# A change to a kernel

A Trainium2 kernel in raw Bass. Each change is traced through the code before it is run; then its result is given, and at the end why.

## The inputs

From the reference program:

~~~python
D_MODEL = 2048
BATCH = 1
SEQ = 512
DEPTH = 1
ATTN_HEAD_DIM = 128
ATTN_WIDTH = D_MODEL // 2
N_ATTN_HEADS = ATTN_WIDTH // ATTN_HEAD_DIM
POOL_WIDTH = D_MODEL // 4
POOL_WINDOWS = (2, 4, 8, 16)
POOL_GROUP = POOL_WIDTH // len(POOL_WINDOWS)
LRU_WIDTH = D_MODEL // 4
N_LRU_BLOCKS = 4
LRU_BLOCK = LRU_WIDTH // N_LRU_BLOCKS
LRU_C = 8.0
CONV_WIDTH = 4
N_IDX_HEADS = 16
IDX_DIM = 64
TOPK_MAX = 256
QUERY_BLOCK = 128
N_BUCKETS = 32
MAX_DISTANCE = 128
MLP_HIDDEN = 4 * D_MODEL
NORM_EPS = 1e-6
COLUMN_SIZES = (ATTN_WIDTH, ATTN_WIDTH, ATTN_WIDTH, N_IDX_HEADS * IDX_DIM, IDX_DIM,
                N_IDX_HEADS, POOL_WIDTH, LRU_WIDTH, LRU_WIDTH)
IN_WIDTH = 3 * ATTN_WIDTH + N_IDX_HEADS * IDX_DIM + IDX_DIM + N_IDX_HEADS + POOL_WIDTH + 2 * LRU_WIDTH
kernel_name = 'hybrid_dsa_pool_rglru_block'
~~~

The reference program's inputs, by name, type and shape:

~~~text
x: float32 [1, 512, 2048]
c: float32 [1, 2048]
positions: int32 [1, 512]
rel_bias: float32 [32, 8]
w_mod: float32 [1, 2048, 12288]
b_mod: float32 [1, 12288]
g_pre_mix: float32 [1, 2048]
g_post_mix: float32 [1, 2048]
g_pre_mlp: float32 [1, 2048]
g_post_mlp: float32 [1, 2048]
w_in: float32 [1, 2048, 5712]
pool_w: float32 [1, 4, 128, 128]
pool_scale: float32 [1, 512]
conv_w: float32 [1, 4, 512]
conv_b: float32 [1, 512]
gate_r_w: float32 [1, 4, 128, 128]
gate_r_b: float32 [1, 512]
gate_i_w: float32 [1, 4, 128, 128]
gate_i_b: float32 [1, 512]
lru_lambda: float32 [1, 512]
g_attn_out: float32 [1, 1024]
g_pool_out: float32 [1, 512]
g_lru_out: float32 [1, 512]
w_out: float32 [1, 2048, 2048]
w_mlp_up: float32 [1, 2048, 8192]
w_mlp_down: float32 [1, 8192, 2048]
~~~

## The kernel

This version passes the check below. Parts that the changes do not touch are left out, as marked.

~~~python
from contextlib import ExitStack
import numpy as np
import concourse.bass as bass
from concourse import mybir
F32 = mybir.dt.float32
F32R = mybir.dt.float32r
BF16 = mybir.dt.bfloat16
I32 = mybir.dt.int32
ALU = mybir.AluOpType
ACT = mybir.ActivationFunctionType
AXX = mybir.AxisListType.X
P = 128
D = 2048
T = 512
KD = D // P
TT = T // P
HEADS, HD = 8, 128
AW = HEADS * HD
IH, ID = 16, 64
# ... lines 20 to 27 left out
NEG = -1e30
TAKEN = -3e38
C_Q, C_K, C_V, C_QI = 0, AW, 2 * AW, 3 * AW
C_KI = C_QI + IH * ID
C_WI = C_KI + ID
C_POOL = C_WI + IH
# ... lines 34 to 38 left out
SG = KD // KS
G_KW, G_QI, G_LRU, G_GATE, G_POOL, G_K, G_Q, G_V = 0, 1, 3, 4, 5, 6, 8, 10
# ... lines 41 to 44 left out
CHUNK = 1024
STEPS = HIDDEN // CHUNK
HT = CHUNK // P
UPG, DNG = CHUNK // 512, D // 512
DS = HT // KS
STEP_SLABS = UPG * SG + DNG * DS
SHIFT1, SCALE1, GATE1, SHIFT2, SCALE2, GATE2 = range(6)
MOD_ORDER = [SCALE1, SHIFT1, GATE1, SCALE2, SHIFT2, GATE2]
# ... lines 53 to 72 stand in the diff
    + [("out0", "AD"), ("out1", "AD"), ("out2", "AD"), ("mod5", "D"), ("out3", "AD")]
)
STAGE = {name: n for n, (name, _) in enumerate(STAGES)}
TURN_HALF = (len(STAGES) + 1) % 2
GROUP_OF = {"s0": 1, "s1": 1} | {f"g{g}": g for g in range(2, PROJ_GROUPS)} | {f"out{d}": PROJ_GROUPS + d for d in range(TT)}
CONV_DONE, U_ARG, SCANNED, GELU_ARG, LRU_DONE, POOL_DIFF, SQ_SUMMED = range(1, 8)
BRANCH_SQ = 10
KW = ID + IH
# ... lines 81 to 83 left out
assert BIAS_FIRST + BIAS_BLOCK * MOD_BLOCKS == N_BIAS
TOPK_AT = 56
PROB_SLOTS, BM_SLOTS = 4, 8
S_BANK, SQ_BANK = 4 * (STAGE["out0"] % 2), 4 * ((STAGE["out0"] + 1) % 2)
O_BANK = SQ_BANK + 1
PT_BANK = (S_BANK + 3, SQ_BANK + 3)
LAG_EXP, LAG_NORM, LAG_TURN, LAG_HI, LAG_LO, LAG_PV = 0, 1, 3, 2, 3, 5
TILE_ORDER = ((0,), (1,), (2,), (3,))
EARLY_SPLITS = RING + (KD - 4) // KS + 1
# ... lines 93 to 101 stand in the diff
    return k % 4 == 3
def steps_by_pool(k):
    return sum(pool_makes(n) for n in range(k))
def bucket_starts():
    exact = NBUCKET // 2
    return [b if b < exact else int(np.ceil(exact * (MAXDIST / exact) ** ((b - exact) / (NBUCKET - exact)) - 1e-9))
            for b in range(NBUCKET)]
def columns():
# ... lines 110 to 119 left out
def build(nc, x, x_turned, columns_in, positions, pos_columns, rel_bias, w_mod_first, w_mod, w_in, w_key,
# ... lines 121 to 130 left out
    with ExitStack() as ctx:
        def sb(name, shape, dt):
            return ctx.enter_context(nc.sbuf_tensor(name, shape, dt))
        def sem(name):
            return ctx.enter_context(nc.semaphore(name))
# ... lines 136 to 138 left out
        ident = sb("ident", [P, P], F32)
# ... lines 140 to 146 left out
        pos_k = sb("pos_k", [P, T], F32)
        pos_q = sb("pos_q", [P, TT], F32)
# ... lines 149 to 156 left out
        w_idx = sb("w_idx", [P, TT, IH], F32)
# ... lines 158 to 167 left out
        def at(kb, name, shape, dt):
            with ExitStack() as e:
                if kb:
                    e.enter_context(nc.sbuf_tensor(f"below_{name}", [P, int(kb * 256)], F32))
                return e.enter_context(nc.sbuf_tensor(name, shape, dt))
# ... lines 173 to 191 left out
        score = at(4, "score", [P, TT, T], F32)
        qi_hi = at(84, "qi_hi", [P, IH // 2, T], F32R)
        qi_lo = at(100, "qi_lo", [P, IH // 2, T], F32R)
        ki_hi = [at(116, "ki_hi0", [P, T], F32R), at(0, "ki_hi1", [P, T], F32R)]
        ki_lo = [at(118, "ki_lo0", [P, T], F32R), at(2, "ki_lo1", [P, T], F32R)]
        relu = at(120, "relu", [P, 2, T], F32)
        widx_t = at(148, "widx_t", [P, T], F32)
# ... lines 199 to 238 left out
        def mod_slot(g):
            n = g - MOD_EARLY
# ... lines 241 to 253 left out
        psum = ctx.enter_context(nc.psum_tensor("psum", [P, 8, 512], F32))
        def bank(stage, b):
            return psum[:, 4 * (stage % 2) + b, :]
        raw_landed = [sem(f"raw_landed{i}") for i in range(RING)]
        hi_ready, lo_pool, lo_dve, slab_used = sem("hi_ready"), sem("lo_pool"), sem("lo_dve"), sem("slab_used")
        stage_done, act_freed, dve_freed = sem("stage_done"), sem("act_freed"), sem("dve_freed")
        dve_chain, act_chain, pool_chain = sem("dve_chain"), sem("act_chain"), sem("pool_chain")
        ident_ready, cols_in, pos_in, x_landed = sem("ident_ready"), sem("cols_in"), sem("pos_in"), [sem(f"x_landed{t}") for t in range(TT)]
        mod_landed, mod_step = [sem(f"mod_landed{i}") for i in range(2)], sem("mod_step")
        ring_landed, ring_used = [sem(f"ring_landed{i}") for i in range(4)], sem("ring_used")
        rows_copied, cols_done = sem("rows_copied"), sem("cols_done")
        c_ready, start_done, xsq_ready, xsum_done, xn_ready = sem("c_ready"), sem("start_done"), sem("xsq_ready"), sem("xsum_done"), sem("xn_ready")
        bias_done, bias_copied, key_copied = sem("bias_done"), sem("bias_copied"), sem("key_copied")
        start_ready = sem("start_ready")
        consts, rb_in, blk_ready, reach_ready = sem("consts"), sem("rb_in"), sem("blk_ready"), sem("reach_ready")
        step_dve, step_pool, step_used = sem("step_dve"), sem("step_pool"), sem("step_used")
        bias_stored = [sem(f"bias_stored{i}") for i in range(2)]
        vec_ready, c_tanh, diag_ready = sem("vec_ready"), sem("c_tanh"), sem("diag_ready")
        root_ready, rinv_ready = sem("root_ready"), sem("rinv_ready")
        mul_ready, h_hi_ready, h_ready = sem("mul_ready"), sem("h_hi_ready"), sem("h_ready")
        turned, turned_used = sem("turned"), sem("turned_used")
# ... lines 275 to 280 stand in the diff
        mask_done, gate_col, gate_stored, g_landed = sem("mask_done"), sem("gate_col"), sem("gate_stored"), sem("g_landed")
        bias_landed = [sem(f"bias_landed{i}") for i in range(BM_SLOTS)]
        bm_ready = sem("bm_ready")
        qk_hi, q_lo_ready, k_lo_ready = sem("qk_hi"), sem("q_lo_ready"), sem("k_lo_ready")
        s_done, max_ready, exp_ready, probs_ready, pt_done, pt_hi_ready, pt_lo_ready = (
            sem("s_done"), sem("max_ready"), sem("exp_ready"), sem("probs_ready"), sem("pt_done"),
            sem("pt_hi_ready"), sem("pt_lo_ready"))
        pv_done, o_ready, sq_ready, sq_used = sem("pv_done"), sem("o_ready"), sem("sq_ready"), sem("sq_used")
        mixed_full, mixed_hi, mixed_ready = sem("mixed_full"), sem("mixed_hi"), sem("mixed_ready")
        x_again, x1_ready, x1_stored = [sem(f"x_again{t}") for t in range(TT)], sem("x1_ready"), [sem(f"x1_stored{t}") for t in range(TT)]
        y2_zero, y2_done, y2_squared = sem("y2_zero"), sem("y2_done"), sem("y2_squared")
        up_relu, up_used, u2_ready = sem("up_relu"), sem("up_used"), sem("u2_ready")
        x1_back, final_ready, out_stored = sem("x1_back"), sem("final_ready"), sem("out_stored")
        class Chain:
            def __init__(self, eng, counter):
                self.eng, self.counter, self.n = eng, counter, 0
            def put(self, instruction):
                instruction.then_inc(self.counter, 1)
                self.n += 1
                return self.n
            def wait(self, n=None):
                self.eng.wait_ge(self.counter, self.n if n is None else n)
            def link(self, instruction):
                self.put(instruction)
                self.wait()
        def slab_source(s):
            g, j = divmod(s, SG)
            if s < 2 * SG:
                j, g = divmod(s, 2)
            k = slice(KS * j, KS * j + KS)
            if g == G_KW:
                return w_key[:, k, :], KW
            if g < PROJ_GROUPS:
                col = {G_QI: C_QI, G_QI + 1: C_QI + 512, G_LRU: C_LRU, G_GATE: C_GATE, G_POOL: C_POOL, G_K: C_K,
# ... lines 315 to 324 left out
        def wait_stage(eng, name):
            if name in GROUP_OF:
                eng.wait_ge(slab_used, SG * (GROUP_OF[name] + 1))
            else:
                counted = [k for k, _ in STAGES if k not in GROUP_OF]
                eng.wait_ge(stage_done, counted.index(name) + 1)
# ... lines 331 to 344 left out
        def _(sp):
# ... lines 346 to 350 left out
            def load_mod(g):
                j, k = divmod(g, KD)
                dst, slot, _ = mod_slot(g)
                if g >= MOD_EARLY + 2:
                    sp.wait_ge(mod_step, g - MOD_EARLY - 1)
                else:
                    sp.wait_ge(ring_used, MOD_EARLY)
                m = MOD_ORDER[j] - 2
                sp.dma_start(dst, w_mod_d[:, k, D * m:D * (m + 1)]).then_inc(mod_landed[slot], 16)
            def load_ring(g):
                b, q = divmod(g, 4)
# ... lines 362 to 365 left out
            for t in range(TT):
                sp.dma_start(x_t[:, 4 * t:4 * t + 4, :], x_turned[:, 4 * t:4 * t + 4, :]).then_inc(x_landed[t], 16)
            for b in range(MOD_BLOCKS):
                for q in range(4):
                    load_ring(4 * b + q)
                load_slab(2 * b)
                load_slab(2 * b + 1)
            for s in range(2 * SG - 2, PROJ_SLABS):
# ... lines 374 to 386 stand in the diff
                        sp.dma_start(gates_w[:, k, :, :], w.rearrange("a g c d -> c (a g) d")).then_inc(gates_in, 16)
                if s == 44:
                    sp.wait_ge(gate_col, 1)
                    store_gate(sp, 0)
                if s == 50:
                    sp.dma_start(pool_ws[:], pool_w.rearrange("a g c d -> c (a g) d")).then_inc(pool_in, 16)
            load_slab(PROJ_SLABS + 2)
# ... lines 394 to 399 left out
            for s in range(PROJ_SLABS, MLP0):
# ... lines 401 to 410 left out
                if SG <= k < SG + KD:
                    load_mod(5 * KD + k - SG)
# ... lines 413 to 415 left out
                if k == SG + KD + 1:
                    sp.wait_ge(mod_step, 6 * KD - MOD_EARLY)
                    sp.dma_start(x_in[2][:], x_d[:, 2, :]).then_inc(x_again[2], 16)
            def load_mlp(s, i, local):
                wait_count = MLP0 - PROJ_SLABS - RING + 1 + local
                sp.wait_ge(lo_dve, i * STEP_SLABS + wait_count)
                if local < UPG * SG:
                    g, j = divmod(local, SG)
                    src = w_up_d[:, KS * j:KS * j + KS, bass.ds(i * CHUNK + 512 * g, 512)]
                else:
                    g, j = divmod(local - UPG * SG, DS)
# ... lines 427 to 455 left out
        def _(pool):
# ... lines 457 to 465 left out
            ch.wait()
# ... lines 467 to 473 left out
            ch.wait()
# ... lines 475 to 479 left out
            ch.wait()
# ... lines 481 to 491 left out
            def low(s):
                pool.wait_ge(hi_ready, s + 1)
                n = KW if s < 2 * SG and s % 2 == G_KW else 512
# ... lines 495 to 517 left out
            for it in range(HEADS * TT):
                b = bm[:, it % BM_SLOTS, :]
                pool.wait_ge(bias_landed[it % BM_SLOTS], 16 * (it // BM_SLOTS + 1))
                nc.gpsimd.tensor_tensor(b, b, mask[:, it % TT, :], ALU.add).then_inc(bm_ready, 1)
# ... lines 522 to 535 left out
        def _(pe):
            def begin(n):
                if n >= 2:
                    if freed("A", n - 1):
                        pe.wait_ge(act_freed, freed("A", n - 1))
                    if freed("D", n - 1):
                        pe.wait_ge(dve_freed, freed("D", n - 1))
            def three(o, a_hi, a_lo, b_hi, b_lo, first, last):
                nc.tensor.matmul(o, a_hi, b_hi, start=first, stop=False)
                nc.tensor.matmul(o, a_hi, b_lo, start=False, stop=False)
                return nc.tensor.matmul(o, a_lo, b_hi, start=False, stop=last)
            def weights(slot, j, cols):
                return w_hi[:, slot, j, cols], w_lo[:, slot, j, cols]
            def features_out(stage, slot, j, act, kt, first, last_, tiles=4):
                for b in range(tiles):
                    last = three(bank(stage, b), *weights(slot, j, slice(P * b, P * b + P)),
                                 act[0][:, kt, :], act[1][:, kt, :], first, last_)
                return last
            def tokens_out(stage, slot, j, act, kt, first, last_, tiles=range(TT)):
                for b in tiles:
                    tok = slice(P * b, P * b + P)
# ... lines 557 to 563 stand in the diff
                    wait_lo(pe, s)
                    for k in range(KS):
                        if ready is not None:
                            pe.wait_ge(ready, KS * j + k + 1)
# ... lines 568 to 573 stand in the diff
                pe.wait_ge(mod_step, KD * (j + 1) - MOD_EARLY)
                acc = acc_b if j % 2 else acc_a
                for k in range(KD):
                    last = nc.tensor.matmul(bank(n, 0)[:, k:k + 1], acc[:, P * k:P * k + P], ones[:, 0:1],
                                            start=True, stop=True)
                last.then_inc(stage_done, 1)
            def transposed(o, src, kt):
                for t in range(TT):
# ... lines 582 to 584 left out
            def bias_bank(i):
                o = psum[:, BIAS_BANK[i % 2], :]
                if i >= 2:
                    pe.wait_ge(bias_copied, i - 1)
                for part in range(3):
                    for j in range(4):
                        k = 4 * i + j
                        if part == 0 and pool_makes(k):
                            pe.wait_ge(step_pool, steps_by_pool(k) + 1)
                        elif part == 0:
                            pe.wait_ge(step_dve, k - steps_by_pool(k) + 1)
                        last = nc.tensor.matmul(o[32 * j:32 * j + 32, :], blk_part[:, part, :], steps[:, k % STEP_SLOTS, :],
                                                start=part == 0, stop=part == 2)
                        if part == 2:
# ... lines 599 to 601 left out
            def mod_rows_of(b):
                for q in range(4):
# ... lines 604 to 607 left out
                    for j in range(4):
                        last = nc.tensor.matmul(psum[32 * j:32 * j + 32, MOD_BANK, :], c_pad[:, 4 * q + j, :], mod_ring[:, g % 4, j, :],
                                                start=q == 0, stop=q == 3)
                    last.then_inc(ring_used, 1)
            def mod_columns_of(b):
                pe.wait_ge(rows_copied, b + 1)
                for t in range(4):
                    last = nc.tensor.matmul(psum[:, MOD_BANK, t:t + 1], mod_rows[:, P * t:P * t + P], ones[:, 0:1],
                                            start=True, stop=True)
                last.then_inc(cols_done, 1)
            def first_slabs(b):
                for s, stage, tiles in ((2 * b, STAGE["s0"], 1), (2 * b + 1, STAGE["s1"], 4)):
                    wait_lo(pe, s)
                    for k in range(KS):
                        kt = KS * b + k
                        pe.wait_ge(h_ready, kt + 1)
                        for t in range(tiles):
                            cols = slice(0, KW) if tiles == 1 else slice(P * t, P * t + P)
                            o = psum[0:KW, KI_BANK, :] if tiles == 1 else psum[:, QI_BANK + t, :]
                            last = three(o, *weights(s % RING, k, cols), h_hi[:, kt, :], h_lo[:, kt, :], kt == 0, kt == KD - 1)
                    last.then_inc(slab_used, 1)
            pe.wait_ge(start_ready, 1)
            nc.tensor.matmul(psum[:, BIAS_BANK[0], 0:1], start_row[0:1, :], ones[0:1, 0:1], start=True,
                             stop=True).then_inc(start_done, 1)
            for k in range(KD):
                pe.wait_ge(xsq_ready, k + 1)
                last = nc.tensor.matmul(psum[:, XSUM_BANK, :], ones[:], x_sq[:, k, :], start=k == 0, stop=k == KD - 1)
# ... lines 635 to 639 left out
            for b in range(MOD_BLOCKS):
                i = BIAS_FIRST + BIAS_BLOCK * b
                mod_rows_of(b)
                bias_bank(i)
                bias_bank(i + 1)
                mod_columns_of(b)
                bias_bank(i + 2)
                if b >= 1:
# ... lines 648 to 676 stand in the diff
            pe.wait_ge(branch_dve, CONV_DONE)
            for k, name in enumerate(("rgate", "igate")):
                n = STAGE[name]
                begin(n)
                for b in range(CT):
                    last = nc.tensor.matmul(bank(n, b), gates_w[:, k, b, :], xc[:, b, :], start=True, stop=True)
                last.then_inc(stage_done, 1)
            mod_sum(3)
            group(G_POOL, STAGE["g5"], features_out, h)
            group(G_K, STAGE["g6"], features_out, h)
            group(G_K + 1, STAGE["g7"], features_out, h)
            mod_sum(4)
            group(G_Q, STAGE["g8"], features_out, h)
            group(G_Q + 1, STAGE["g9"], features_out, h)
            n = STAGE["poolmm"]
            begin(n)
            pe.wait_ge(pool_in, 16)
            pe.wait_ge(branch_dve, POOL_DIFF)
            for b in range(CT):
                last = nc.tensor.matmul(bank(n, b), pool_ws[:, b, :], (pool_b, pool_c)[b % 2][:, b, PAD:], start=True,
                                        stop=True)
            last.then_inc(stage_done, 1)
            group(G_V, STAGE["g10"], tokens_out, h)
            n = STAGE["ssq"]
            begin(n)
            pe.wait_ge(branch_dve, SQ_SUMMED)
            for b, sq in enumerate((pool_sq, lru_sq)):
                last = nc.tensor.matmul(bank(n, b), ones[:], sq[:, 0, :], start=True, stop=True)
            last.then_inc(stage_done, 1)
            group(G_V + 1, STAGE["g11"], tokens_out, h)
            pe.wait_ge(act_freed, freed("A", STAGE["ssq"] + 1))
            def scores_of(it):
                hd, t = divmod(it, TT)
# ... lines 710 to 714 left out
                tok = slice(P * t, P * t + P)
                three(psum[:, S_BANK + it % 3, :], q_hi[:, hd % 2, tok], q_lo[:, hd, tok], k_hi[:, hd % 2, :],
                      k_lo[:, hd, :], True, True).then_inc(s_done, 1)
            def transpose_of(it):
                if it == 0:
                    pe.wait_ge(act_freed, freed("A", STAGE["g11"] + 1))
                    pe.wait_ge(dve_freed, freed("D", STAGE["g11"] + 1))
# ... lines 722 to 724 left out
                for k in range(TT):
                    last = nc.tensor.transpose(psum[:, PT_BANK[it % 2], P * k:P * k + P],
                                               probs[:, it % PROB_SLOTS, P * k:P * k + P], ident[:])
                last.then_inc(pt_done, 1)
            def values_of(pair):
                hd, half = divmod(pair, TT // 2)
                if half == 0 and hd >= 2:
                    pe.wait_ge(o_ready, hd - 1)
                pe.wait_ge(pt_lo_ready, 2 * pair + 2)
                cols = slice(HD * hd, HD * hd + HD)
                o = psum[:, O_BANK + hd % 2, 2 * P * half:2 * P * half + 2 * P]
                for k in range(TT):
                    last = three(o, v_hi[:, k, cols], v_lo[:, k, cols], pt_hi[:, pair % 2, k, :], pt_lo[:, pair % 2, k, :],
                                 k == 0, k == TT - 1)
                last.then_inc(pv_done, 1)
            def square_sum(hd):
                pe.wait_ge(sq_ready, hd + 1)
                nc.tensor.matmul(psum[:, SQ_BANK, :], ones[:], attn_sq[:], start=hd == 0, stop=hd == HEADS - 1).then_inc(sq_used, 1)
# ... lines 743 to 757 left out
            for d in range(TT):
                if d < TT - 1:
                    group(PROJ_GROUPS + d, STAGE[f"out{d}"], tokens_out, (m_hi, m_lo),
                          ready=mixed_ready if d == 0 else None, tile=out_tile)
# ... lines 762 to 777 left out
            pe.wait_ge(act_freed, a0)
            pe.wait_ge(dve_freed, d0)
            def turn_x1(kt):
                if kt >= 4:
                    pe.wait_ge(turned_used, kt - 3)
                transposed(psum[:, 4 * TURN_HALF + kt % 4, :], y1, kt).then_inc(turned, 1)
            def mlp_step(i, first_step, stages=UPG + DNG):
                for u in range(stages):
                    if not first_step or u >= UPG:
                        if u < UPG:
                            pe.wait_ge(dve_freed, i * DNG + (d0 - UPG + 1 + u))
                        elif u < 2 * UPG:
                            pe.wait_ge(act_freed, i * UPG + (a0 + 1 + u - UPG))
                        else:
                            pe.wait_ge(dve_freed, i * DNG + (d0 + u - 2 * UPG + 1))
# ... lines 793 to 817 left out
            def last_stage(i):
                u = UPG + DNG - 1
                pe.wait_ge(dve_freed, i * DNG + (d0 + u - 2 * UPG + 1))
# ... lines 821 to 833 left out
        def _(act):
# ... lines 835 to 843 left out
            def done(name):
                wait_stage(act, name)
            def squares(src, dst, col):
                return nc.scalar.activation(dst, src, ACT.Square, accum_out=col)
            def evacuate(name, dst, n, banks):
                done(name)
                for b in banks:
                    ch.put(nc.scalar.activation(dst[:, 4 * n + b, :], bank(STAGE[name], b), ACT.Copy))
                ch.wait()
                act.sem_inc(act_freed, 1)
# ... lines 854 to 871 left out
            nc.scalar.activation(x_root[:], psum[:, XSUM_BANK, :], ACT.Sqrt, bias=eps_c[:], scale=1.0 / D).then_inc(root_ready, 1)
            def bias_store(i):
# ... lines 874 to 876 left out
                nc.scalar.activation(bias_out[:, i % 2, :], psum[:, BIAS_BANK[i % 2], :], ACT.Copy).then_inc(bias_copied, 1)
# ... lines 878 to 883 left out
            for b in range(MOD_BLOCKS):
# ... lines 885 to 888 left out
                nc.scalar.activation(mod_rows[:], psum[:, MOD_BANK, :], ACT.Copy).then_inc(rows_copied, 1)
# ... lines 890 to 899 left out
            def split_to(s, upto):
                while s < upto:
                    split(s)
                    s += 1
                return s
            s = split_to(s, 2 * SG + 3)
            done("s0")
            nc.scalar.activation(ki_hi[0][0:ID, :], psum[0:ID, KI_BANK, :], ACT.Copy).then_inc(act_hi, 1)
            nc.scalar.activation(widx_t[ID:KW, :], psum[ID:KW, KI_BANK, :], ACT.Copy).then_inc(widx_copied, 1)
# ... lines 909 to 939 stand in the diff
            copy_out("g4", lambda b: gate_in[:, b, :])
            act.sem_inc(branch_act, 1)
            for k, (name, dst) in enumerate((("rgate", r_t), ("igate", i_t))):
                done(name)
                for b in range(CT):
                    ch.put(nc.scalar.activation(dst[:, b, :], bank(STAGE[name], b), ACT.Tanh, bias=half_b[:, k, b:b + 1],
                                                scale=0.5))
                ch.wait()
                act.sem_inc(act_freed, 1)
# ... lines 949 to 953 left out
            s = split_to(s, SG * 5 + 5)
# ... lines 955 to 959 left out
            s = split_to(s, SG * 6 + 3)
# ... lines 961 to 966 left out
            s = split_to(s, SG * 7 + 3)
            act.wait_ge(mod_step, MOD_PROJ)
            copy_out("g6", lambda b: k_t[:, b, :])
            s = split_to(s, SG * 8 + 3)
            copy_out("g7", lambda b: k_t[:, 4 + b, :])
            act.wait_ge(dve_freed, freed("D", STAGE["mod4"] + 1))
            s = split_to(s, SG * 9 + 3)
            copy_out("g8", lambda b: q_t[:, b, :], scale=HD ** -0.5)
            s = split_to(s, SG * 10 + 3)
            copy_out("g9", lambda b: q_t[:, 4 + b, :], scale=HD ** -0.5)
            act.wait_ge(mask_done, TT)
            done("poolmm")
            n = STAGE["poolmm"]
            for b in range(CT):
                ch.put(nc.scalar.activation(pool_o[:, b, :], bank(n, b), ACT.Copy, scale=cols("pool_scale")[:, b:b + 1]))
            ch.wait()
            act.sem_inc(act_freed, 1)
# ... lines 984 to 990 left out
            for g in (10, 11):
                s = split_to(s, SG * (g + 1) + 3)
                if g == 10:
                    done("ssq")
                done(f"g{g}")
# ... lines 996 to 998 left out
                for b in range(TT):
                    c0 = 512 * (g - 10)
                    nc.scalar.activation(v_hi[:, b, c0:c0 + 512], bank(STAGE[f"g{g}"], b), ACT.Copy).then_inc(act_hi, 1)
                act.wait_ge(act_hi, 9 + 4 * (g - 9))
                act.sem_inc(act_freed, 1)
                if g == 10:
                    for b in range(2):
                        ch.put(nc.scalar.activation(rnorm[:, b, :], bank(STAGE["ssq"], b), ACT.Sqrt, bias=eps_c[:], scale=1.0 / GW))
                    ch.wait()
                    act.sem_inc(act_freed, 1)
# ... lines 1009 to 1014 left out
            def pt_split(it):
                act.wait_ge(pt_done, it + 1)
                pair, half = divmod(it, 2)
                if pair >= 2:
                    act.wait_ge(pv_done, pair - 1)
                nc.scalar.activation(pt_hi[:, pair % 2, :, P * half:P * half + P],
                                     psum[:, PT_BANK[it % 2], :].rearrange("p (k q) -> p k q", k=TT), ACT.Copy).then_inc(pt_hi_ready, 1)
            def head_out(hd):
                act.wait_ge(pv_done, TT // 2 * (hd + 1))
                nc.scalar.activation(attn[:, hd, :], psum[:, O_BANK + hd % 2, :], ACT.Copy).then_inc(o_ready, 1)
# ... lines 1025 to 1061 left out
            for d in range(TT):
# ... lines 1063 to 1065 left out
                for t in range(TT):
# ... lines 1067 to 1071 left out
                    squares(bank(STAGE[f"out{d}"], t), sq_out[:], stat[:, 3 + d, t:t + 1]).then_inc(out_squared, 1)
# ... lines 1073 to 1079 left out
                act.sem_inc(act_freed, 1)
# ... lines 1081 to 1092 left out
            def up_stage(i, u):
                act.wait_ge(slab_used, i * STEP_SLABS + (MLP0 + SG * (u + 1)))
                for b in range(4):
                    if not isinstance(i, int) or 4 * u + b >= 2:
                        act.wait_ge(up_used, i * HT + (4 * u + b - 1))
                    nc.scalar.activation(u_relu[:, b % 2, :], bank(n0 + u, b), ACT.Relu).then_inc(up_relu, 1)
                act.wait_ge(up_relu, i * HT + (4 * u + 4))
                act.sem_inc(act_freed, 1)
# ... lines 1101 to 1120 left out
        def _(dve):
            ch = Chain(dve, dve_chain)
            V = nc.vector
            def done(name):
                wait_stage(dve, name)
            def free():
                ch.wait()
                dve.sem_inc(dve_freed, 1)
# ... lines 1129 to 1137 left out
            def mod_add(g):
                j, k = divmod(g, KD)
                acc = acc_b if j % 2 else acc_a
                slab, slot, turn = mod_slot(g)
                dve.wait_ge(mod_landed[slot], 16 * (turn + 1))
                if k == 0:
                    if j >= 4:
                        wait_stage(dve, f"mod{j - 2}")
                    if j == 3:
                        for stored in bias_stored:
                            dve.wait_ge(stored, 16 * N_BIAS // 2)
                    V.tensor_scalar(acc[:], slab, c_act[:, k:k + 1], None, ALU.mult).then_inc(mod_step, 1)
                else:
                    dve.wait_ge(mod_step, g - MOD_EARLY)
                    V.scalar_tensor_tensor(acc[:], slab, c_act[:, k:k + 1], acc[:], ALU.mult, ALU.add).then_inc(mod_step, 1)
# ... lines 1153 to 1159 left out
            ch.wait()
# ... lines 1161 to 1166 left out
            ch.wait()
# ... lines 1168 to 1170 left out
            ch.wait()
# ... lines 1172 to 1177 left out
            def bias_steps(i):
                for k in range(4 * i, 4 * i + 3):
                    if k >= STEP_SLOTS:
                        dve.wait_ge(step_used, k - STEP_SLOTS + 1)
                    V.tensor_scalar(steps[:, k % STEP_SLOTS, :], pos_k[:], reach[:, k:k + 1], None, ALU.is_le).then_inc(step_dve, 1)
# ... lines 1183 to 1193 left out
            def mod_columns(b):
# ... lines 1195 to 1198 left out
                V.scalar_tensor_tensor(mul[:, 0, k], mod[:, 0, k], 1.0, cols("g_pre1")[:, k], ALU.add, ALU.mult).then_inc(mul_ready, 1)
# ... lines 1200 to 1214 left out
            def mod_out(j):
                done(f"mod{j}")
                ch.link(V.tensor_tensor(mod[:, j, :], bank(STAGE[f"mod{j}"], 0)[:, 0:KD], cols(f"b_mod{j}"), ALU.add))
                dve.sem_inc(dve_freed, 1)
# ... lines 1219 to 1221 left out
                if j in (0, 3):
                    k = j // 3
                    ch.link(V.scalar_tensor_tensor(mul[:, k, :], mod[:, j, :], 1.0, cols(f"g_pre{k + 1}"), ALU.add, ALU.mult))
                if j in (1, 4):
                    dve.sem_inc(mul_ready, 1)
            def evacuate(name, dst, n, banks):
                done(name)
                for b in banks:
                    ch.put(V.tensor_copy(dst[:, 4 * n + b, :], bank(STAGE[name], b)))
                free()
            def scaled_identity(first, end, at_):
                for t in range(first, end):
                    V.tensor_scalar(diag[:, t, :], ident[:], stat[:, 2, at_ + t:at_ + t + 1], None, ALU.mult).then_inc(diag_ready, 1)
            def h_low(sub, k, src, hi, lo):
                ch.link(V.tensor_scalar(h_full[:, k % 2, :], src, mul[:, sub, k:k + 1], mod[:, (1, 4)[sub], k:k + 1],
                                        ALU.mult, ALU.add))
# ... lines 1238 to 1250 left out
            def beside(s):
                for g in mods_beside(s):
                    mod_add(g)
                if TOPK_AT <= s < TOPK_AT + TT * ROUNDS // 2:
                    for r in (2 * (s - TOPK_AT), 2 * (s - TOPK_AT) + 1):
                        topk_round(*divmod(r, ROUNDS))
            def is_late(t):
                ch.link(V.tensor_scalar(late[:], pos_k[:], pos_q[:, t:t + 1], None, ALU.is_gt))
            def topk_round(t, r):
                ch.link(V.max(top8[:], score[:, t, :]))
                ch.link(V.match_replace(score[:, t, :], top8[:], score[:, t, :], TAKEN))
                if r == ROUNDS - 1:
                    is_late(t)
                    ch.link(V.scalar_tensor_tensor(score[:, t, :], score[:, t, :], TAKEN / 2, late[:], ALU.is_gt, ALU.max))
                    if t == 0:
                        wait_stage(dve, "igate")
                    V.tensor_scalar(mask[:, t, :], score[:, t, :], NEG, None, ALU.mult).then_inc(mask_done, 1)
            def beside_to(s, upto):
                while s < upto:
                    beside(s)
                    s += 1
                return s
            def low(dst, stage, b, hi, signal, n_hi):
                dve.wait_ge(act_hi, n_hi)
                V.tensor_tensor(dst, bank(stage, b), hi.bitcast(F32), ALU.subtract).then_inc(signal, 1)
            s = beside_to(2 * SG, 2 * SG)
            done("s0")
            for k in (0, 1):
                for part in (ki_hi, ki_lo):
                    ch.put(V.memset(part[k][ID * (1 - k):ID * (1 - k) + ID, :].bitcast(F32), 0.0))
            ch.wait()
            dve.wait_ge(act_hi, 1)
            V.tensor_tensor(ki_lo[0][0:ID, :], psum[0:ID, KI_BANK, :], ki_hi[0][0:ID, :].bitcast(F32),
# ... lines 1284 to 1315 stand in the diff
            dve.wait_ge(branch_act, 1)
            taps = cols("conv_w")
            for b in range(CT):
                tap = [taps[:, CT * j + b:CT * j + b + 1] for j in range(4)]
                ch.link(V.tensor_scalar(xc[:, b, :], lru_in[:, b, :], tap[3], cols("conv_b")[:, b:b + 1], ALU.mult, ALU.add))
                for j in (2, 1, 0):
                    w = 3 - j
                    ch.link(V.scalar_tensor_tensor(xc[:, b, w:], lru_in[:, b, :T - w], tap[j], xc[:, b, w:], ALU.mult, ALU.add))
            dve.sem_inc(branch_dve, 1)
            mod_out(2)
            s = beside_to(s, SG * 5 + 3)
            dve.wait_ge(branch_act, 3)
            for b in range(CT):
                ch.put(V.tensor_scalar(r_t[:, b, :], r_t[:, b, :], 1.0, sp_[:, b:b + 1], ALU.add, ALU.mult))
            ch.link(V.scalar_tensor_tensor(xc[:], i_t[:], 1.0, xc[:], ALU.add, ALU.mult))
# ... lines 1331 to 1333 left out
            ch.link(V.scalar_tensor_tensor(xc[:], i_t[:], 1.0, xc[:], ALU.add, ALU.mult))
            dve.wait_ge(branch_act, 5)
            ch.link(V.tensor_tensor(xc[:], xc[:], lru_in[:], ALU.mult))
            for b in range(CT):
                ch.put(V.tensor_tensor_scan(r_t[:, b, :], i_t[:, b, :], xc[:, b, :], 0.0, ALU.mult, ALU.add))
            ch.wait()
            dve.sem_inc(branch_dve, 1)
            s = beside_to(s, SG * 5 + 6)
            dve.wait_ge(branch_act, 6)
            ch.link(V.tensor_scalar(i_t[:], i_t[:], 0.044715, 1.0, ALU.mult, ALU.add))
            ch.link(V.tensor_tensor(i_t[:], i_t[:], gate_in[:], ALU.mult))
            dve.sem_inc(branch_dve, 1)
            s = beside_to(s, SG * 6)
            dve.wait_ge(branch_act, 7)
            ch.link(V.scalar_tensor_tensor(gate_in[:], lru_in[:], 1.0, gate_in[:], ALU.add, ALU.mult))
# ... lines 1349 to 1355 stand in the diff
            dve.wait_ge(branch_act, 8)
            src, dst, w = pool_u, pool_b, 1
            for b in range(CT):
                ch.link(V.tensor_tensor(dst[:, b:, PAD:], src[:, b:, PAD:], src[:, b:, PAD - w:PAD - w + T], ALU.add))
                src, dst, w = dst, (pool_c if dst is pool_b else pool_b), 2 * w
            for b in range(CT):
                win = 2 ** (b + 1)
                o = (pool_b, pool_c)[b % 2]
# ... lines 1364 to 1367 left out
            s = beside_to(s, SG * 8 + 2)
            mod_out(4)
            s = beside_to(s, TOPK_AT + TT * ROUNDS // 2)
            dve.wait_ge(branch_act, BRANCH_SQ)
            for n in (CT // 2, CT // 4):
                for sq in (pool_sq, lru_sq):
                    ch.put(V.tensor_tensor(sq[:, 0:n, :], sq[:, 0:n, :], sq[:, n:2 * n, :], ALU.add))
                ch.wait()
# ... lines 1376 to 1379 left out
            for g in (10, 11):
                done(f"g{g}")
# ... lines 1382 to 1384 left out
                for b in range(TT):
                    c0 = 512 * (g - 10)
                    k = 4 * (g - 10) + b
                    low(v_lo[:, b, c0:c0 + 512], STAGE[f"g{g}"], b, v_hi[:, b, c0:c0 + 512], idx_ready, 10 + k)
                dve.wait_ge(idx_ready, 9 + 4 * (g - 9))
                dve.sem_inc(dve_freed, 1)
                if g == 10:
                    dve.wait_ge(root_ready, 2)
                    for k, (o, g) in enumerate(((pool_o, "g_pool"), (lru_o, "g_lru"))):
                        ch.link(V.reciprocal(rnorm[:, k, :], rnorm[:, k, :]))
                        for b in range(CT):
                            ch.put(V.scalar_tensor_tensor(o[:, b, :], o[:, b, :], cols(g)[:, b:b + 1], rnorm[:, k, :],
                                                          ALU.mult, ALU.mult))
                    ch.wait()
# ... lines 1399 to 1403 left out
            def logits(it):
                hd, t = divmod(it, TT)
# ... lines 1406 to 1410 left out
                V.tensor_tensor_reduce(out=probs[:, j, :], in0=psum[:, S_BANK + it % 3, :], in1=bm[:, it % BM_SLOTS, :], scale=-1.0,
                                       scalar=3e38, op0=ALU.add, op1=ALU.min, accum_out=nmax[:, j:j + 1]).then_inc(max_ready, 1)
# ... lines 1413 to 1417 left out
            def pt_split(it):
                dve.wait_ge(pt_hi_ready, it + 1)
                pair, half = divmod(it, 2)
                q = slice(P * half, P * half + P)
                V.tensor_tensor(pt_lo[:, pair % 2, :, q], psum[:, PT_BANK[it % 2], :].rearrange("p (k q) -> p k q", k=TT),
                                pt_hi[:, pair % 2, :, q].bitcast(F32), ALU.subtract).then_inc(pt_lo_ready, 1)
# ... lines 1424 to 1461 left out
            for d in range(TT):
# ... lines 1463 to 1472 left out
                for t in range(TT):
# ... lines 1474 to 1479 left out
                    if d == TT - 1:
# ... lines 1481 to 1483 left out
                        V.scalar_tensor_tensor(y1[:, t, :], y1[:, t, :], stat[:, 2, t:t + 1], x_in[t][:], ALU.mult,
                                               ALU.add).then_inc(x1_ready, 1)
# ... lines 1486 to 1518 left out
            def add_stage(i, d, last_step=False):
                dve.wait_ge(slab_used, i * STEP_SLABS + (MLP0 + UPG * SG + DS * (d + 1)))
                for t in range(TT):
# ... lines 1522 to 1528 left out
                    else:
                        last = V.tensor_tensor(y, y, bank(n0 + UPG + d, t), ALU.add)
                    if last_step:
                        last.then_inc(y2_done, 1)
                    elif t == TT - 1:
                        last.then_inc(dve_freed, 1)
                if last_step:
                    dve.wait_ge(y2_done, TT * d + TT)
                    dve.sem_inc(dve_freed, 1)
# ... lines 1538 to 1564 left out
            for t in range(TT):
                dve.wait_ge(tile_done, TT - 1 + t + 1)
                y = y2[:, t, 512 * d:512 * d + 512]
                V.tensor_tensor(y, y, bank(n0 + UPG + d, t), ALU.add).then_inc(y2_done, 1)
# ... lines 1569 to 1574 left out
                for half in (slice(0, D // 2), slice(D // 2, D)):
                    V.scalar_tensor_tensor(x1_in[:, t, half], y2[:, t, half], stat[:, 2, t:t + 1], x1_in[:, t, half], ALU.mult,
                                           ALU.add).then_inc(final_ready, 1)
# ... lines 1578 to 1615 left out
~~~

## The check

Each version is built for the chip and then run in the instruction-level simulator with its race detector on. The run must end, and the outputs must be finite and agree with the reference within bounds. A version can fail by a data race, a semaphore race, a deadlock, NaN or inf, wrong values, a read of memory that it has not written, or a refusal by the build. The simulator fills memory that was never written with NaN and refuses most reads of bytes that still belong to an earlier tile.

## Change 1, to the kernel above

~~~diff
--- before.py
+++ after.py
@@ -53,20 +53,18 @@
 MOD_EARLY = 2 * KD
 MOD_BLOCKS = KD // KS
 MOD_PROJ = 3 * KD
-MOD_DOTS = 3 * SG
-MOD_AGAIN = 3 * SG + 3
+MOD_AGAIN = 4 * SG
+MOD_MORE = 3 * SG
 def mods_beside(s):
-    if 2 * SG <= s < 3 * SG:
+    if 2 * SG <= s < 4 * SG:
         i = s - 2 * SG
         first = MOD_EARLY + 3 * (i // 2) + 2 * (i % 2)
         return [first] if i % 2 else [first, first + 1]
-    if MOD_AGAIN <= s < MOD_AGAIN + 2 * KD:
-        return [MOD_EARLY + KD + s - MOD_AGAIN]
+    if MOD_AGAIN <= s < MOD_AGAIN + MOD_MORE:
+        return [MOD_EARLY + MOD_MORE + s - MOD_AGAIN]
     return []
-DOTS_MOD = MOD_EARLY + 3 * SG // 2
 STAGES = (
-    [("s0", "AD"), ("s1", "AD"), ("g2", "AD"), ("widx", "D")]
-    + [(f"dots{n}", "A") for n in range(TT * IH // 4)]
+    [("s0", "AD"), ("s1", "AD"), ("g2", "AD"), ("widx", "")]
     + [("g3", "A"), ("mod2", "D"), ("g4", "A"), ("rgate", "A"), ("igate", "A"), ("mod3", "D"), ("g5", "A"), ("g6", "A"),
        ("g7", "A"), ("mod4", "D"), ("g8", "A"), ("g9", "A"), ("poolmm", "A"), ("g10", "AD"), ("ssq", "A"),
        ("g11", "AD")]
@@ -93,9 +91,16 @@
 assert EARLY_SPLITS <= SG + 3
 def freed(who, n):
     return sum(who in by for _, by in STAGES[:n])
+DOT_PAIRS = TT * IH // 2
+PAIRS_AFTER = (2,) * SG + (3, 3) + (2,) * (SG - 3) + (0,)
+assert sum(PAIRS_AFTER) == DOT_PAIRS and sum(PAIRS_AFTER[:SG]) == DOT_PAIRS // 2
+DOT_BANK = 4
 def dots_of(n):
-    pair, n = divmod(n, 2 * IH)
-    return 2 * pair + n % 2, n // 2
+    return n % TT, n // TT
+def pairs_after(i):
+    return range(sum(PAIRS_AFTER[:i]), sum(PAIRS_AFTER[:i + 1]))
+def dot_bank(k):
+    return DOT_BANK + k % 4
 def out_tile(n):
     return (n + HEADS) % KD
 def pool_makes(k):
@@ -275,6 +280,7 @@
         act_hi = sem("act_hi")
         idx_ready, widx_copied = sem("idx_ready"), sem("widx_copied")
         relu_ready, relu_used, score_done = sem("relu_ready"), sem("relu_used"), sem("score_done")
+        dots_done, widx_read = sem("dots_done"), sem("widx_read")
         gates_in, pool_in = sem("gates_in"), sem("pool_in")
         branch_act, branch_dve = sem("branch_act"), sem("branch_dve")
         out_squared, tile_done = sem("out_squared"), sem("tile_done")
@@ -374,13 +380,6 @@
                 for g in mods_beside(s):
                     load_mod(g)
                 load_slab(s + 2)
-                if s == 2 * SG + 2:
-                    sp.wait_ge(idx_ready, 1)
-                    sp.dma_start(ki_hi[1][ID:P, :].bitcast(F32), ki_hi[0][0:ID, :].bitcast(F32)).then_inc(key_copied, 16)
-                    sp.dma_start(ki_lo[1][ID:P, :].bitcast(F32), ki_lo[0][0:ID, :].bitcast(F32)).then_inc(key_copied, 16)
-                if s == MOD_DOTS:
-                    for t in range(TT):
-                        load_mod(DOTS_MOD + t)
                 if s == MOD_AGAIN + 1:
                     sp.wait_ge(score_done, 1)
                     for k, w in enumerate((gate_r_w, gate_i_w)):
@@ -557,7 +556,7 @@
                     last = three(bank(stage, b), act[0][:, kt, tok], act[1][:, kt, tok],
                                  *weights(slot, j, slice(0, 512)), first, last_)
                 return last
-            def group(g, stage, emit, act, ready=None, tile=lambda n: n, **how):
+            def group(g, stage, emit, act, ready=None, tile=lambda n: n, after=lambda j: None, **how):
                 begin(stage)
                 for j in range(SG):
                     s = g * SG + j
@@ -568,6 +567,7 @@
                         n = KS * j + k
                         last = emit(stage, s % RING, k, act, tile(n), n == 0, n == KD - 1, **how)
                     last.then_inc(slab_used, 1)
+                    after(j)
             def mod_sum(j):
                 n = STAGE[f"mod{j}"]
                 begin(n)
@@ -648,29 +648,41 @@
                     first_slabs(b - 1)
             first_slabs(MOD_BLOCKS - 1)
             h = (h_hi, h_lo)
-            group(G_QI + 1, STAGE["g2"], features_out, h)
-            n = STAGE["widx"]
-            begin(n)
-            pe.wait_ge(widx_copied, 1)
-            for t in range(TT):
-                last = nc.tensor.transpose(bank(n, 0)[:, IH * t:IH * t + IH], widx_t[ID:KW, P * t:P * t + P],
-                                           ident[ID:KW, ID:KW])
-            last.then_inc(stage_done, 1)
-            pe.wait_ge(key_copied, 32)
-            for m in range(TT * IH // 4):
-                if m == 0:
+            def key_weights():
+                n = STAGE["widx"]
+                begin(n)
+                pe.wait_ge(widx_copied, 1)
+                for t in range(TT):
+                    last = nc.tensor.transpose(bank(n, 2)[:, IH * t:IH * t + IH], widx_t[ID:KW, P * t:P * t + P],
+                                               ident[ID:KW, ID:KW])
+                last.then_inc(stage_done, 1)
+            def dots_pair(n):
+                if n == 0:
+                    pe.wait_ge(key_copied, 32)
                     pe.wait_ge(idx_ready, 1 + IH // 4)
-                elif dots_of(4 * m)[1] == IH // 2:
+                elif n == 1:
+                    pe.wait_ge(widx_read, 1)
+                elif n >= 2:
+                    pe.wait_ge(relu_ready, 2 * n - 2)
+                if n == DOT_PAIRS // 2:
                     pe.wait_ge(idx_ready, 1 + IH // 2)
-                n = STAGE[f"dots{m}"]
-                begin(n)
-                for b in range(4):
-                    t, hd = dots_of(4 * m + b)
+                for k in (2 * n, 2 * n + 1):
+                    t, hd = dots_of(k)
                     tok = slice(P * t, P * t + P)
-                    last = three(bank(n, b), qi_hi[:, hd // 2, tok], qi_lo[:, hd // 2, tok], ki_hi[hd % 2][:],
+                    last = three(psum[:, dot_bank(k), :], qi_hi[:, hd // 2, tok], qi_lo[:, hd // 2, tok], ki_hi[hd % 2][:],
                                  ki_lo[hd % 2][:], True, True)
-                last.then_inc(stage_done, 1)
-            group(G_LRU, STAGE["g3"], features_out, h)
+                last.then_inc(dots_done, 1)
+            def after_g2(j):
+                if j == 0:
+                    key_weights()
+                for n in pairs_after(j):
+                    dots_pair(n)
+            def after_g3(j):
+                for n in pairs_after(SG + j):
+                    dots_pair(n)
+            group(G_QI + 1, STAGE["g2"], features_out, h, after=after_g2)
+            group(G_LRU, STAGE["g3"], features_out, h, after=after_g3)
+            pe.wait_ge(relu_ready, 2 * DOT_PAIRS)
             mod_sum(2)
             group(G_GATE, STAGE["g4"], features_out, h)
             pe.wait_ge(gates_in, 32)
@@ -909,31 +921,35 @@
             act.wait_ge(widx_copied, 1)
             act.wait_ge(act_hi, 1)
             act.sem_inc(act_freed, 1)
-            for g in (1, 2):
-                s = split_to(s, SG * (g + 1) + 3)
+            def relus(pairs):
+                for n in pairs:
+                    act.wait_ge(dots_done, n + 1)
+                    for k in (2 * n, 2 * n + 1):
+                        if k >= 2:
+                            act.wait_ge(relu_used, k - 1)
+                        nc.scalar.activation(relu[:, k % 2, :], psum[:, dot_bank(k), :], ACT.Relu).then_inc(relu_ready, 1)
+            def index_high(g):
                 done("s1" if g == 1 else "g2")
                 for b in range(4):
                     o = psum[:, QI_BANK + b, :] if g == 1 else bank(STAGE["g2"], b)
                     nc.scalar.activation(qi_hi[:, 4 * (g - 1) + b, :], o, ACT.Copy).then_inc(act_hi, 1)
                 act.wait_ge(act_hi, 1 + 4 * g)
                 act.sem_inc(act_freed, 1)
-            for m in range(TT * IH // 4):
-                done(f"dots{m}")
-                for b in range(4):
-                    k = 4 * m + b
-                    if k >= 2:
-                        act.wait_ge(relu_used, k - 1)
-                    nc.scalar.activation(relu[:, k % 2, :], bank(STAGE[f"dots{m}"], b), ACT.Relu).then_inc(relu_ready, 1)
-                act.wait_ge(relu_ready, 4 * m + 4)
-                act.sem_inc(act_freed, 1)
+            act.wait_ge(idx_ready, 1)
+            for part in (ki_hi, ki_lo):
+                act.dma_start(part[1][ID:P, :].bitcast(F32), part[0][0:ID, :].bitcast(F32)).then_inc(key_copied, 16)
+            index_high(1)
+            for j in range(2 * SG):
+                s = split_to(s, 2 * SG + 4 + j)
+                if j == SG - 1:
+                    index_high(2)
+                relus(pairs_after(j))
             def copy_out(name, dst, scale=1.0):
                 done(name)
                 for b in range(4):
                     ch.put(nc.scalar.activation(dst(b), bank(STAGE[name], b), ACT.Copy, scale=scale))
                 ch.wait()
                 act.sem_inc(act_freed, 1)
-            s = split_to(s, SG * 4 + 3)
-            act.wait_ge(score_done, 1)
             copy_out("g3", lambda b: lru_in[:, b, :])
             act.sem_inc(branch_act, 1)
             s = split_to(s, SG * 5 + 3)
@@ -1284,32 +1300,36 @@
                             ALU.subtract).then_inc(idx_ready, 1)
             dve.wait_ge(idx_ready, 1)
             dve.sem_inc(dve_freed, 1)
-            for g in (1, 2):
-                s = beside_to(s, SG * (g + 1) + (3 if g == 2 else 0))
+            def index_low(g):
                 done("s1" if g == 1 else "g2")
                 for b in range(4):
                     k = 4 * (g - 1) + b
                     low(qi_lo[:, k, :], STAGE["s1" if g == 1 else "g2"], b, qi_hi[:, k, :], idx_ready, 2 + k)
                 dve.wait_ge(idx_ready, 1 + 4 * g)
                 dve.sem_inc(dve_freed, 1)
+            def add_dots(pairs):
+                for n in pairs:
+                    for k in (2 * n, 2 * n + 1):
+                        t, hd = dots_of(k)
+                        dve.wait_ge(relu_ready, k + 1)
+                        if hd:
+                            dve.wait_ge(relu_used, k - TT + 1)
+                        V.scalar_tensor_tensor(score[:, t, :], relu[:, k % 2, :], w_idx[:, t, hd:hd + 1], score[:, t, :],
+                                               ALU.mult, ALU.add).then_inc(relu_used, 1)
+            index_low(1)
+            for t in range(TT):
+                ch.put(V.tensor_scalar(score[:, t, :], pos_k[:], pos_q[:, t:t + 1], NEG, ALU.is_gt, ALU.mult))
             done("widx")
             for t in range(TT):
-                ch.put(V.tensor_scalar(w_idx[:, t, :], bank(STAGE["widx"], 0)[:, IH * t:IH * t + IH], (IH * ID) ** -0.5, None,
+                ch.put(V.tensor_scalar(w_idx[:, t, :], bank(STAGE["widx"], 2)[:, IH * t:IH * t + IH], (IH * ID) ** -0.5, None,
                                        ALU.mult))
-            free()
-            for k in range(TT * IH):
-                t, hd = dots_of(k)
-                if k % (2 * IH) == 0:
-                    for u in (t, t + 1):
-                        ch.put(V.tensor_scalar(score[:, u, :], pos_k[:], pos_q[:, u:u + 1], NEG, ALU.is_gt, ALU.mult))
-                    ch.wait()
-                dve.wait_ge(relu_ready, k + 1)
-                if hd:
-                    dve.wait_ge(relu_used, k - 1)
-                V.scalar_tensor_tensor(score[:, t, :], relu[:, k % 2, :], w_idx[:, t, hd:hd + 1], score[:, t, :], ALU.mult,
-                                       ALU.add).then_inc(relu_used, 1)
-                if k % IH == IH - 1:
-                    mod_add(DOTS_MOD + k // IH)
+            ch.wait()
+            dve.sem_inc(widx_read, 1)
+            for j in range(2 * SG):
+                s = beside_to(s, 2 * SG + j + 1)
+                if j == SG - 1:
+                    index_low(2)
+                add_dots(pairs_after(j))
             dve.wait_ge(relu_used, TT * IH)
             dve.sem_inc(score_done, 1)
             s = beside_to(s, SG * 4 + 3)
@@ -1349,7 +1369,7 @@
             wait_stage(dve, "mod3")
             ch.link(V.scalar_tensor_tensor(lru_o[:], r_t[:], 0.5, gate_in[:], ALU.mult, ALU.mult))
             dve.sem_inc(branch_dve, 1)
-            s = beside_to(s, MOD_AGAIN + 2 * KD)
+            s = beside_to(s, MOD_AGAIN + MOD_MORE)
             for t_ in (pool_u, pool_b, pool_c):
                 ch.put(V.memset(t_[:, :, 0:PAD], 0.0))
             ch.wait()
~~~

### Trace

1. Hunks in order.
- Constants: `mods_beside` covers slabs 2·SG to 4·SG and then MOD_MORE more; `DOTS_MOD` goes; sixteen `dots` stages leave STAGES, and `widx` frees nothing.
- Helpers: `PAIRS_AFTER`, `pairs_after`, `dot_bank` (PSUM banks 4 to 7), and a new head-major `dots_of`.
- Semaphores `dots_done` and `widx_read`.
- SP: the key copies and the four dots mods leave.
- PE: `group` gains `after`; widx moves to bank(n, 2); dot pairs interleave with g2 and g3, then wait `relu_ready` 64.
- Act: issues the key DMAs, `index_high`, `relus`; its wait on `score_done` before `lru_in` goes.
- DVE: `index_low`, earlier score initialisation, `add_dots`, mods in the same loop.
- DVE tail: `beside_to(s, MOD_AGAIN + MOD_MORE)`.

2. Constants. `sum(PAIRS_AFTER)` is 2·SG + 6 + 2(SG − 3) = 4·SG. DOT_PAIRS is 32, so SG = 8 and KS = 2; the first eight sum to 16 and both asserts hold. The tuple has 16 entries. Mods: s=16 gives [32, 33], s=17 gives [34], s=26 gives [47, 48], s=31 gives [55]. From s=32, g = 56 + s − 32, ending at 79 for s=55. Every index from 32 to 79 occurs once, and the left 80 to 95 are loaded by `load_mod(5 * KD + k - SG)`. Sixteen stages were removed, so stage parity, and with it S_BANK, is unchanged.

3. Stage numbers: s0=0, s1=1, g2=2, widx=3, g3=4, mod2=5. g2 and g3 use banks 0 to 3; widx uses bank 6; dots use 4 to 7. DVE's `low` reads s1 through bank(1, b), so s1 lies in 4 to 7. Does widx or pair 0 overwrite s1? `begin(3)` waits for act_freed 2 and dve_freed 2, signalled after `index_high(1)` and `index_low(1)`. Closed. `begin(4)` for g3 needs act_freed 3 and dve_freed 3, which are the g2 evacuations. mod2's `begin(5)` also needs 3 and 3; because act_freed does not cover the dots, `pe.wait_ge(relu_ready, 2 * DOT_PAIRS)` covers bank 4.

4. Dot banks. Pair 0 writes 4 and 5 while DVE may read widx in bank 6, a different bank. Pair 1 writes 6 and 7 after `widx_read`. Pair 2 returns to 4 and 5 after relu_ready 2, which is k=0 and 1. Pair 31 waits for 60, meaning pairs 0 to 29; its banks 6 and 7 were last used by pair 29. Open g2 accumulation sits in other banks; the Trainium skill's PSUM page limits what `start` clears to the output's own bank, so dots cannot disturb it.

5. Operands. k = 4·hd + t. Pairs 0 to 15 use heads 0 to 7, qi slots 0 to 3, for which idx_ready 5 is enough. Pair 16 is head 8 and waits for 9. Each idx_ready increment follows an act_hi wait, so the qi_hi bytes are covered too. The key copies write partitions 64 to 127 of ki_hi[1] and ki_lo[1], while the memset for k=1 covers 0 to 63. Act waits for idx_ready 1 (ki_lo[0] written) and earlier act_hi 1, and PE needs key_copied 32, the full sum of both copies. Act is an HWDGE issuer and neither copy casts. Closed.

6. relu and score. Act's k writes relu[k % 2] after relu_used k−1, so k−2 has been read. DVE at k with hd ≥ 1 waits k−3, which includes k−4, the previous update of the same score[t]. Head 0 follows `ch.wait()` covering score and w_idx. k=63 waits relu_ready 64, relu_used 60. The total 64 equals TT·IH for `score_done`.

7. Can the new loops lock? At j, Act splits slab 19+j. That slab is loaded by SP at s = 17+j, after that s's mods. For j=1, s=18 loads mods 35 and 36; 36 needs mod_step 3, mod 34, which DVE adds in `beside(17)` at its j=1. That follows add_dots(0), whose relus Act has issued at j=0. For j=14, s=31 loads 55, needing mod 53, in beside(30), DVE j=14. For j=15, s=32 loads 56, needing mod 54, also beside(30). The chain always goes back to earlier relus. PE at j uses slab 16+j, already split, and increments slab_used before `after(j)`, so Act's ring demand is met before its relus. At j=7 Act performs index_high(2) after slab_used 24, then relus for pairs 14 and 15; DVE mirrors this, so g3's begin is served.

8. At j=0: PE's key_weights needs widx_copied and both s1 evacuations. DVE does index_low(1) before done("widx"); pair 1 waits for widx_read, which needs only widx. Stage_done 1 is widx and 2 is mod2, matching `counted`. No cycle.

9. Later SP. s=33 waits `score_done` after loading mod 57, which needs mod 55 from DVE j=15; DVE then sets score_done without needing SP beyond s=31. PE waits for gates_in only after g4, slabs 32 to 39. DVE runs beside_to(35), conv, mod_out(2), beside_to(43). With 27 mods done SP may stop at s=37, and DVE resumes after g3's copy, whose Act predecessors need slab 34 only. Mod 64 at s=40 waits for mod2, issued before g4. mod4 needs mod_step 48, reached at beside(55). Act's MOD_PROJ wait is met there too.

10. Moved writes. Mod 48 writes acc_b at s=26, now inside the dots, where it followed them before. `bias_stored` is still awaited. Whether acc_b shares bytes with a dots buffer depends on a declaration that is left out. Score initialisation now follows s1 rather than g2; slab_used 16 shows PE past its start-up work, and g2 reads only h and the weights.

11. The removed wait: Act writes lru_in after done("g3"). Are dot operands still live? slab_used 32 is incremented by PE after pair 31, since PAIRS_AFTER ends in 0, and the Trainium skill's TensorE page has matmuls completing in order. So qi and ki reads are over. DVE's read of relu at k=62 and 63 is not ordered before that write by printed lines: mod_step needed for slab 34 reaches only beside(30), before add_dots(14). It matters only if lru_in shares the 120 to 124 KiB of `relu`, and lru_in's address is left out. gate_in comes after split_to(43), whose slabs from 36 on SP loads after score_done, so that one is ordered.

12. Weighing. Counts, banks, mod coverage and progress all close. Remaining risk is layout only: lru_in against relu, then acc_b against dots buffers, each a possible data race but unsupported by a printed address. The riskiest visible access is pair 1's write to bank 6, closed by `pe.wait_ge(widx_read, 1)`. The forecast is a pass.

Verdict before the run: it passes the check (chance of passing: 77 in 100).

### Result

The version passed the check. It also gave the right result on a Trainium2 chip.

## Why change 1 passed

A near version deadlocked:

~~~text
DeadlockException: Deadlock detected!
simulate(): machine quiescent with 23 timeline(s) still parked — deadlock:
  core 0 I-11039: parked on SemWait { wait: SyncWait { sync_type: semaphore, id: 162, ant_name: Some("relu_ready"), wait_mode: sem_ge_imm, wait_value: Some(1), wait_reg: None }, receive_overhead_ns: 7 }
  core 0 I-1133: parked on SemWait { wait: SyncWait { sync_type: semaphore, id: 104, ant_name: Some("hi_ready"), wait_mode: sem_ge_imm, wait_value: Some(21), wait_reg: None }, receive_overhead_ns: 35 }
[cut]
~~~

From that version to this one:

~~~diff
--- before.py
+++ after.py
@@ -65,5 +65,5 @@
     return []
 STAGES = (
-    [("s0", "AD"), ("s1", "AD"), ("g2", "AD"), ("widx", "D")]
+    [("s0", "AD"), ("s1", "AD"), ("g2", "AD"), ("widx", "")]
     + [("g3", "A"), ("mod2", "D"), ("g4", "A"), ("rgate", "A"), ("igate", "A"), ("mod3", "D"), ("g5", "A"), ("g6", "A"),
        ("g7", "A"), ("mod4", "D"), ("g8", "A"), ("g9", "A"), ("poolmm", "A"), ("g10", "AD"), ("ssq", "A"),
@@ -281,5 +281,5 @@
         idx_ready, widx_copied = sem("idx_ready"), sem("widx_copied")
         relu_ready, relu_used, score_done = sem("relu_ready"), sem("relu_used"), sem("score_done")
-        dots_done = sem("dots_done")
+        dots_done, widx_read = sem("dots_done"), sem("widx_read")
         gates_in, pool_in = sem("gates_in"), sem("pool_in")
         branch_act, branch_dve = sem("branch_act"), sem("branch_dve")
@@ -381,8 +381,4 @@
                     load_mod(g)
                 load_slab(s + 2)
-                if s == 2 * SG + 2:
-                    sp.wait_ge(idx_ready, 1)
-                    sp.dma_start(ki_hi[1][ID:P, :].bitcast(F32), ki_hi[0][0:ID, :].bitcast(F32)).then_inc(key_copied, 16)
-                    sp.dma_start(ki_lo[1][ID:P, :].bitcast(F32), ki_lo[0][0:ID, :].bitcast(F32)).then_inc(key_copied, 16)
                 if s == MOD_AGAIN + 1:
                     sp.wait_ge(score_done, 1)
@@ -666,5 +662,5 @@
                     pe.wait_ge(idx_ready, 1 + IH // 4)
                 elif n == 1:
-                    pe.wait_ge(dve_freed, freed("D", STAGE["widx"] + 1))
+                    pe.wait_ge(widx_read, 1)
                 elif n >= 2:
                     pe.wait_ge(relu_ready, 2 * n - 2)
@@ -940,4 +936,7 @@
                 act.wait_ge(act_hi, 1 + 4 * g)
                 act.sem_inc(act_freed, 1)
+            act.wait_ge(idx_ready, 1)
+            for part in (ki_hi, ki_lo):
+                act.dma_start(part[1][ID:P, :].bitcast(F32), part[0][0:ID, :].bitcast(F32)).then_inc(key_copied, 16)
             index_high(1)
             for j in range(2 * SG):
@@ -1325,5 +1324,6 @@
                 ch.put(V.tensor_scalar(w_idx[:, t, :], bank(STAGE["widx"], 2)[:, IH * t:IH * t + IH], (IH * ID) ** -0.5, None,
                                        ALU.mult))
-            free()
+            ch.wait()
+            dve.sem_inc(widx_read, 1)
             for j in range(2 * SG):
                 s = beside_to(s, 2 * SG + j + 1)
~~~

The weakest place is the issue of the key copies. Pair 0 waits for `key_copied` 32, and DVE's first `add_dots` waits for pair 0's relu. Here Act issues both copies after `act.wait_ge(idx_ready, 1)`, before its slab loop. Its earlier `split_to(s, 2 * SG + 3)` needs slabs only up to 18, which SP loads at s = 16 behind mods 32 and 33, so no mod load that waits for `mod_step` stands ahead of the copies.

In the near version SP issued them at s = 18, behind `load_mod(36)`. That load waits for `mod_step` 3, so for mod 34 in `beside(17)`. DVE had done only `beside(16)` (mods 32 and 33, count 2) and then stood in `add_dots` for pair 0. The cycle is SP, DVE, Act, PE, SP. The message fits: `relu_ready` wait 1 is k = 0. `hi_ready` wait 21 is likely Pool's `low(20)`, whose slab SP loads just after mod 36.

A second cycle stood behind it (not run alone): pair 1 waited for `freed("D", STAGE["widx"] + 1)` = 4. s0, s1 and widx give 3; the fourth is `index_low(2)` at j = 7, behind pair 1's own relus. `pe.wait_ge(widx_read, 1)` asks only for the widx read. The rule, that each engine waits in program order on printed counts, comes from the code, and the two printed waits agree with the first cycle; the rest of the message is cut.

The trace in hindsight. Step 7 decided it: it follows mod 36 to `mod_step` 3 and mod 34 in `beside(17)`, the link that closed the near version's cycle, and shows it resting on earlier relus. Step 5 counts both key copies but does not remark that their place on Act, ahead of the loop, is what frees pair 0. Steps 4 and 8 close the second cycle through `widx_read`. Steps 10 and 11 rest on left-out addresses; the clean race detector and the correct chip output settle those two layout doubts for this version as run, without showing the addresses.

To carry over. When compute is interleaved with a load stream, check that a DMA the first compute needs is not queued behind a load waiting on a later trip of its consumer. When stages are reordered, recount each cumulative "freed" wait against the order in which the engine really signals.
